# A change to a kernel

A Trainium2 kernel in Tile. Each change is traced through the code before it is run; then its result is given, and at the end why.

## The inputs

From the reference program:

~~~python
D_MODEL = 1024
BATCH = 1
SEQ = 512
DEPTH = 1
DEC_BATCH = 1
DEC_SEQ = 32
PAST_LEN = 512
CHUNK = 64
D_MIX = D_MODEL
RET_WIDTH = D_MIX // 2
RET_HEADS = 4
RET_DK = RET_WIDTH // RET_HEADS
RET_DV = RET_WIDTH // RET_HEADS
RET_ROPE_BASE = 10000.0
ATT_WIDTH = D_MIX - RET_WIDTH
ATT_HEADS = 8
ATT_DH = ATT_WIDTH // ATT_HEADS
ATT_ROT = ATT_DH // 4
IDX_HEADS = 8
IDX_DH = 64
IDX_ROT = IDX_DH // 4
TOPK_MAX = 256
ROPE_THETA = 500000.0
Q_BLOCK = 128
D_FF = 2816
LN_EPS = 1e-5
ALPHA = (2.0 * DEPTH) ** 0.25
BETA = (8.0 * DEPTH) ** -0.25
NEG = -1e30
IN_SIZES = (RET_WIDTH, RET_WIDTH, RET_HEADS * RET_DV, RET_HEADS * RET_DV,
            ATT_WIDTH, ATT_WIDTH, ATT_WIDTH, IDX_HEADS * IDX_DH, IDX_DH, IDX_HEADS)
IN_BETA = (1.0, 1.0, BETA, 1.0, 1.0, 1.0, BETA, 1.0, 1.0, 1.0)
D_IN = sum(IN_SIZES)
kernel_name = "hybrid_retention_dsa_streaming_encoder_step"
F32 = jnp.float32
_drawn_inputs = setup_inputs
def setup_inputs(seed: int = 0) -> dict:
    key = jax.random.key(seed)
    ks = jax.random.split(key, 32)
    nrm = jax.random.normal
    d_in_scale = jnp.asarray(np.concatenate([np.full((s,), b, np.float32) for s, b in zip(IN_SIZES, IN_BETA)]))
    return {
        'x_prompt': nrm(ks[0], (BATCH, SEQ, D_MODEL), F32),
        'x_sample': nrm(ks[1], (DEC_BATCH, DEC_SEQ, D_MODEL), F32),
        'c_prompt': nrm(ks[2], (BATCH, D_MODEL), F32),
        'c_sample': nrm(ks[3], (DEC_BATCH, D_MODEL), F32),
        'cache_k': nrm(ks[4], (DEPTH, DEC_BATCH, PAST_LEN, ATT_HEADS, ATT_DH), F32),
        'cache_v': nrm(ks[5], (DEPTH, DEC_BATCH, PAST_LEN, ATT_HEADS, ATT_DH), F32),
        'cache_idx_k': nrm(ks[6], (DEPTH, DEC_BATCH, PAST_LEN, IDX_DH), F32),
        'state_ret': nrm(ks[7], (DEPTH, DEC_BATCH, RET_HEADS, RET_DK, RET_DV), F32),
        'w_cond': nrm(ks[8], (DEPTH, D_MODEL, 9 * D_MODEL), F32) * (0.1 * D_MODEL ** -0.5),
        'b_cond': nrm(ks[9], (DEPTH, 9 * D_MODEL), F32) * 0.01,
        'ffn1_w_gate': nrm(ks[10], (DEPTH, D_MODEL, D_FF), F32) * D_MODEL ** -0.5,
        'ffn1_w_up': nrm(ks[11], (DEPTH, D_MODEL, D_FF), F32) * D_MODEL ** -0.5,
        'ffn1_w_down': nrm(ks[12], (DEPTH, D_FF, D_MODEL), F32) * (BETA * D_FF ** -0.5),
        'ln1_g': 1.0 + 0.02 * nrm(ks[13], (DEPTH, D_MODEL), F32),
        'ln1_b': 0.02 * nrm(ks[14], (DEPTH, D_MODEL), F32),
        'w_in': nrm(ks[15], (DEPTH, D_MODEL, D_IN), F32) * (D_MODEL ** -0.5) * d_in_scale,
        'w_out': nrm(ks[16], (DEPTH, D_MIX, D_MODEL), F32) * (BETA * D_MIX ** -0.5),
        'ln2_g': 1.0 + 0.02 * nrm(ks[17], (DEPTH, D_MODEL), F32),
        'ln2_b': 0.02 * nrm(ks[18], (DEPTH, D_MODEL), F32),
        'ffn2_w_gate': nrm(ks[19], (DEPTH, D_MODEL, D_FF), F32) * D_MODEL ** -0.5,
        'ffn2_w_up': nrm(ks[20], (DEPTH, D_MODEL, D_FF), F32) * D_MODEL ** -0.5,
        'ffn2_w_down': nrm(ks[21], (DEPTH, D_FF, D_MODEL), F32) * (BETA * D_FF ** -0.5),
        'ln3_g': 1.0 + 0.02 * nrm(ks[22], (DEPTH, D_MODEL), F32),
        'ln3_b': 0.02 * nrm(ks[23], (DEPTH, D_MODEL), F32),
    }
def setup_inputs(seed=0):
    import zlib
    import numpy as np
    out = dict(_drawn_inputs(seed))
    spreads = {}
    factors = {'ln2_g': 2.846, 'ln2_b': 2.875, 'ln3_g': 2.819, 'ln3_b': 2.91}
    for name, (base, spread) in spreads.items():
        noise = np.random.default_rng([zlib.crc32(name.encode()), seed]).standard_normal(out[name].shape)
        drawn = base * np.exp(spread * noise) if base else spread * noise
        out[name] = __import__('jax').numpy.asarray(drawn.astype(out[name].dtype))
    for name, factor in factors.items():
        out[name] = (out[name] * factor).astype(out[name].dtype)
    return out
~~~

## The kernel

This version passes the check below. Parts that the changes do not touch are left out, as marked.

~~~python
import math
from contextlib import ExitStack
import numpy as np
import concourse.bass as bass
import concourse.tile as tile
from concourse import mybir
from concourse._compat import with_exitstack
F32 = mybir.dt.float32
FR = mybir.dt.float32r
I32 = mybir.dt.int32
AF = mybir.ActivationFunctionType
ALU = mybir.AluOpType
NOSYNC = mybir.DependencyInfo(mybir.DependencyClass.NoSync, mybir.DependencyReason.DATA)
P = 128
D = 1024
ND = D // P
TP = 512
TS = 32
T = TP + TS
HT = T // 2
FF = 2816
NF = FF // P
ALPHA = 2.0 ** 0.25
EPS = 1e-5
NEG = -1e30
MARK = -3.4e38
GAM = [1.0 - 2.0 ** (-5.0 - h) for h in range(4)]
HALVES = ((0, HT), (HT, T))
SEGS = ((((0, HT), 0),), (((HT, TP), 0), ((TP, T), 1)))
DOWN_G = ((0, 8), (8, 15), (15, 22))
AHEAD = 2
@with_exitstack
def encoder_layer_kernel(ctx, tc, xT, cT, wc1, w_cond, b_condT, lnp, w_gu1, w_dn1, w_in, w_out, w_gu2, w_dn2,
                         ckT, cv, cikT, s0, cmat, ropes, dec, csm,
                         yT, akT, avT, ikT, st_p, st_s):
    nc = tc.nc
    ctx.enter_context(nc.allow_low_precision("operands are split exactly into two float32r parts"))
    const = ctx.enter_context(tc.tile_pool(name="const", bufs=1))
    up = ctx.enter_context(tc.tile_pool(name="up", bufs=34))
    wr = ctx.enter_context(tc.tile_pool(name="wr", bufs=3))
    wh = ctx.enter_context(tc.tile_pool(name="wh", bufs=4))
    sp = ctx.enter_context(tc.tile_pool(name="sp", bufs=4))
    sm = ctx.enter_context(tc.tile_pool(name="sm", bufs=4))
    pp = ctx.enter_context(tc.tile_pool(name="pp", bufs=4, space=bass.MemoryType.PSUM))
    def unit(name, dt=F32):
        return up.tile([P, 2, T], dt, name=name, tag="u")
    def scr(name, shape=None, dt=F32):
        return sp.tile(shape or [P, T], dt, name=name, tag="s", bufs=3)
    def half_scr(name, shape=None):
        return sp.tile(shape or [P, HT], F32, name=name, tag="t", bufs=4)
    def bank(tag, name):
        return pp.tile([P, 512], F32, name=name, tag=tag, bufs=dict(a=3, l=2, t=2, o=1)[tag])
    last = {}
    def ordered(kind, r):
        if kind in last:
            tc.add_manual_dep(r.ins, last[kind], NOSYNC, reason="order of issue")
        last[kind] = r.ins.name
    def load(*a):
        ordered("load", nc.sync.dma_start(*a))
    def mm(*a, **kw):
        ordered("pe", nc.tensor.matmul(*a, **kw))
    def turned(*a):
        ordered("pe", nc.tensor.transpose(*a))
# ... lines 64 to 66 left out
    def resume(job, base):
        n = next(job, None)
        if n is not None:
            jobs.append((base + n, job))
    def spawn(job):
        resume(job, now[0] + 1)
    def tick():
        now[0] += 1
        due = [j for t, j in jobs if t <= now[0]]
        jobs[:] = [x for x in jobs if x[0] > now[0]]
        for job in due:
            resume(job, now[0])
    c_sb = const.tile([P, ND, 2], F32, name="c_sb")
    load(c_sb, cT)
    cm = const.tile([P, 2 * P + 32], F32, name="cm")
    load(cm, cmat)
    ident, ones, e0 = cm[:, 0:P], cm[:, P:2 * P], cm[:, 2 * P:]
    bc = const.tile([P, 72], F32, name="bc")
    load(bc, b_condT)
    modT = const.tile([P, 2, 72], F32, name="modT")
    lp = const.tile([P, 6, ND], F32, name="lp")
    load(lp, lnp)
    cz = const.tile([P, ND, 32], F32, name="cz")
    nc.vector.memset(cz, 0.0)
    ct = const.tile([P, ND, 2], F32, name="ct")
    nc.scalar.activation(ct, c_sb, AF.Tanh, scale=0.5)
    nc.vector.tensor_scalar(ct, ct, 0.5, 0.5, op0=ALU.mult, op1=ALU.add)
    nc.vector.tensor_mul(cz[:, :, 0:2], ct, c_sb)
    def mod(r, m):
        return modT[:, r, 8 * m:8 * m + 8]
    def fetch_w(src, n, name):
        raw = wr.tile([P, ND, P], F32, name=f"wr_{name}", tag="wr")
        load(raw[:, :n, :], src)
        return raw
    def split_w(raw, n, name, lo_eng=None, pool=None, pin=False):
        if pool is None:
            hl = wh.tile([P, 2, ND, P], FR, name=f"wh_{name}", tag="wh")
            hi, lo = hl[:, 0], hl[:, 1]
        else:
            hi, lo = (pool.tile([P, ND, P], FR, name=f"wu_{name}", tag="u") for _ in range(2))
        c = nc.scalar.copy(hi[:, :n, :], raw[:, :n, :])
        if pin:
            tc.keep_in_program_order(c)
        (lo_eng or nc.gpsimd).tensor_tensor(lo[:, :n, :], raw[:, :n, :], hi[:, :n, :].bitcast(F32), op=ALU.subtract)
        return hi, lo
    def mm3(ps, hl, k, act, a, b, start, stop):
        hi, lo = hl
        mm(ps, hi[:, k, :], act[:, 0, a:b], start=start, stop=False)
        mm(ps, hi[:, k, :], act[:, 1, a:b], start=False, stop=False)
        mm(ps, lo[:, k, :], act[:, 0, a:b], start=False, stop=stop)
    stream = []
    split = []
    def ensure(n):
        while len(split) < n and stream:
            src, cnt, kw = stream.pop(0)
            split.append(split_w(fetch_w(src, cnt, "w"), cnt, "w", **kw))
    def next_w():
        ensure(1 + AHEAD)
        return split.pop(0)
    def queue_w(src, n=ND, **kw):
        stream.append((src, n, kw))
    def new_h(name):
        return [unit(f"{name}{d}", FR) for d in range(ND)]
    def k_outer(accs, act, i, step=2):
        a, b = HALVES[i]
        for k in range(ND):
            for hl, ps in accs:
                mm3(ps, hl, k, act[k], a, b, k == 0, k == ND - 1)
            if k % step == step - 1:
                tick()
    def ffn_mm(st, h, which, i):
        hls, banks = st
        if hls[which] is None:
            hls[which] = next_w()
        a, b = HALVES[i]
        ps = bank("a" if which == 0 else "lt"[i], f"gu{which}_{i}")[:, :HT]
        for k in range(ND):
            mm3(ps, hls[which], k, h[k], a, b, k == 0, k == ND - 1)
        banks[which, i] = ps
        tick()
    def ffn_act(st, hid, i):
        a, b = HALVES[i]
        pg, pu = st[1][0, i], st[1][1, i]
        t = half_scr("tnh")
        nc.scalar.activation(t, pg, AF.Tanh, scale=0.5)
        nc.vector.scalar_tensor_tensor(t, t, 1.0, pg, op0=ALU.add, op1=ALU.mult)
        nc.vector.tensor_tensor(t, t, pu, op=ALU.mult)
        nc.scalar.copy(hid[:, 0, a:b], t)
        nc.vector.tensor_tensor(hid[:, 1, a:b], t, hid[:, 0, a:b].bitcast(F32), op=ALU.subtract)
    def ffn_up(h, hid):
        st = [None, None], {}
        for which in range(2):
            for i in range(2):
                ffn_mm(st, h, which, i)
        for i in range(2):
            ffn_act(st, hid, i)
    def xv(xr, d):
        return xr[d // 2][:, d % 2, :]
    def proj_residual(act, xr, coef, order, finish, need=()):
        last = order[-1][2] - 1
        hls, banks, left = {}, {}, {}
        Q = scr("Q", [P, 2, HT])
        S = scr("S", [P, 2, HT])
        def shift(i):
# ... lines 171 to 174 left out
            pr = sp.tile([P, HT], FR, name="shr", tag="t", bufs=4)
# ... lines 176 to 182 left out
            for j in range(4):
                nc.vector.tensor_tensor(xr[j][:, :, a:b], xr[j][:, :, a:b], cb, op=ALU.subtract)
            for j in range(2):
                for e in range(2):
                    xe = xr[j][:, e, a:b]
                    if j + e == 0:
                        nc.scalar.activation(Q[:, i], xe, AF.Square)
                    else:
                        t = half_scr("sq")
                        nc.scalar.activation(t, xe, AF.Square)
# ... lines 193 to 199 left out
        waiting = [[], []]
        def gather(d, i):
            a, b = HALVES[i]
            x = xv(xr, d)
            t = half_scr("sq")
            nc.scalar.activation(t, x[:, a:b], AF.Square)
            nc.vector.tensor_add(S[:, i], S[:, i], x[:, a:b])
            nc.vector.tensor_add(Q[:, i], Q[:, i], t)
        for d, k0, k1, i in order:
# ... lines 209 to 216 left out
            ps = banks[d, i]
            for k in range(k0, k1):
                hl, e = hls[d, k]
                mm3(ps[:, :HT], hl, e, act[k], a, b, k == 0, k == last)
            if k1 - 1 < last:
                tick()
                continue
            x = xv(xr, d)
            for (sa, sb), r in SEGS[i]:
                nc.vector.scalar_tensor_tensor(x[:, sa:sb], ps[:, sa - a:sb - a], coef[r][:, d:d + 1], x[:, sa:sb],
                                               op0=ALU.mult, op1=ALU.add)
            if d == 3:
                spawn(shift(i))
            if d > 3:
                if waiting[i] is None:
                    gather(d, i)
                else:
                    waiting[i].append(d)
            if d == 7:
                spawn(finish(i, S, Q))
            tick()
    def ln_half(xr, S, Q, i):
        a, b = HALVES[i]
        pm = bank("t", "pm")
        mm(pm[:, :HT], ones, S[:, i], start=True, stop=True)
        pv = bank("t", "pv")
        mm(pv[:, :HT], ones, Q[:, i], start=True, stop=True)
        v, z = half_scr("lnv"), half_scr("lnz")
        y = sp.tile([P, HT], F32, name="lny", tag="rs", bufs=2)
        nc.scalar.activation(z, pm[:, :HT], AF.Square)
        nc.vector.scalar_tensor_tensor(v, pv[:, :HT], EPS, z, op0=ALU.add, op1=ALU.subtract)
        rsqrt(v, y, z)
        m = half_scr("lnm")
        nc.scalar.copy(m, pm[:, :HT])
        mean = m.unsqueeze(1).to_broadcast([P, 2, HT])
        for j in range(4):
            nc.gpsimd.tensor_tensor(xr[j][:, :, a:b], xr[j][:, :, a:b], mean, op=ALU.subtract)
        return y
    def rsqrt(v, y, z):
        yi = y.bitcast(I32)
        nc.vector.tensor_scalar(yi, v.bitcast(I32), 1, None, op0=ALU.logical_shift_right)
        nc.vector.tensor_scalar(yi, yi, -1, 0x5F3759DF, op0=ALU.mult, op1=ALU.add)
        for _ in range(3):
            nc.vector.scalar_tensor_tensor(z, y, -0.5, y, op0=ALU.mult, op1=ALU.mult)
            nc.vector.tensor_tensor(z, z, v, op=ALU.mult)
            nc.vector.scalar_tensor_tensor(y, z, 1.5, y, op0=ALU.add, op1=ALU.mult)
    def ln_to_h(xr, G, B, name):
        hn = []
        rs = [None, None]
        def finish(i, S, Q):
            yield 1
            rs[i] = ln_half(xr, S, Q, i)
            if i == 0:
                yield 3
                ensure(4)
                hn.extend(new_h(name))
            a0 = HALVES[i][0]
            for d in range(ND):
                x, h = xv(xr, d), hn[d]
                t = half_scr("ht")
                for (a, b), r in SEGS[i]:
                    u = t[:, a - a0:b - a0]
                    nc.vector.scalar_tensor_tensor(u, x[:, a:b], G[r][:, d:d + 1], rs[i][:, a - a0:b - a0],
                                                   op0=ALU.mult, op1=ALU.mult)
                    nc.scalar.activation(h[:, 0, a:b], u, AF.Identity, bias=B[r][:, d:d + 1])
                    nc.vector.scalar_tensor_tensor(h[:, 1, a:b], u, B[r][:, d:d + 1], h[:, 0, a:b].bitcast(F32),
                                                   op0=ALU.add, op1=ALU.subtract)
        return hn, rs, finish
    def residual_next(xr, rs, al, j):
        for i, (a, b) in enumerate(HALVES):
            rb = rs[i].unsqueeze(1).to_broadcast([P, 2, HT])
            tc.keep_in_program_order(nc.gpsimd.tensor_tensor(xr[j][:, :, a:b], xr[j][:, :, a:b], rb, op=ALU.mult))
        for d in (2 * j, 2 * j + 1):
            tc.keep_in_program_order(nc.scalar.activation(xv(xr, d), xv(xr, d), AF.Identity, bias=al[1][:, d:d + 1],
                                                          scale=al[0][:, d:d + 1]))
    def small(name):
        return const.tile([P, ND], F32, name=name)
    def mod_consts(n, msh, msc, lg, lb):
        G, B = [], []
        for r in range(2):
            g, bb = small(f"G{n}{r}"), small(f"B{n}{r}")
            nc.vector.tensor_scalar(g, mod(r, msc), 1.0, None, op0=ALU.add)
            nc.vector.tensor_mul(bb, g, lb)
            nc.vector.tensor_add(bb, bb, mod(r, msh))
            nc.vector.tensor_mul(g, g, lg)
            G.append(g)
            B.append(bb)
        return G, B
    def gate_coef(n, m, c):
        out = []
        for r in range(2):
            g = small(f"C{n}{r}")
            nc.vector.tensor_scalar(g, mod(r, m), c, c, op0=ALU.mult, op1=ALU.add)
            out.append(g)
        return out
    def alpha_ln(n, lg, lb):
        ag, ab = small(f"ag{n}"), small(f"ab{n}")
        nc.vector.tensor_scalar(ag, lg, ALPHA, None, op0=ALU.mult)
        nc.vector.tensor_scalar(ab, lb, ALPHA, None, op0=ALU.mult)
        return ag, ab
    DN = [(d, *g, i) for d in range(6) for g in DOWN_G for i in range(2)]
    DN += [(6, 0, 8, 0), (6, 0, 8, 1), (6, 8, 15, 0), (6, 8, 15, 1), (6, 15, 22, 0)]
    DN += [(7, *g, 0) for g in DOWN_G] + [(6, 15, 22, 1)] + [(7, *g, 1) for g in DOWN_G]
    OUT = [(d, 0, 8, i) for i in range(2) for d in range(ND)]
    def queue_ffn(w_gu, w_dn, f0):
        for f in range(f0, NF):
            for which in range(2):
                queue_w(w_gu[f, which])
        for d in range(ND):
            for k0, k1 in DOWN_G:
                queue_w(w_dn[d][:, k0:k1, :], k1 - k0)
    queue_ffn(w_gu1, w_dn1, 2)
    for c in range(4):
        queue_w(w_in[c], lo_eng=nc.gpsimd if c else nc.vector, pool=up)
    for c in [4] + [17 + hh + 4 * j for hh in range(4) for j in range(3)] + [
            5 + c + 4 * j for c in range(4) for j in range(3)] + [29, 30, 31, 32]:
        queue_w(w_in[c])
    for d in range(ND):
        queue_w(w_out[d], lo_eng=nc.vector if d % 2 else None, pool=up if d > 3 else None)
    queue_ffn(w_gu2, w_dn2, 0)
    xr = [unit(f"xr{j}") for j in range(4)]
    h = new_h("h1_")
    g1 = const.tile([P, 2, ND], F32, name="g1")
    sts = [([None, None], {}) for _ in range(2)]
    ACC = ((0, 0, 0, "a"), (0, 0, 1, "a"), (0, 1, 0, "a"), (0, 1, 1, "o"), (1, 0, 0, "t"), (1, 0, 1, "t"))
    done = [0] * len(ACC)
    def catch_up(n, top):
        f, which, i, tag = ACC[n]
        hls, banks = sts[f]
        a, b = HALVES[i]
        if top > done[n] and done[n] == 0:
            banks[which, i] = bank(tag, "gu_e")[:, :HT]
        while done[n] < top:
            k = done[n]
            mm3(banks[which, i], hls[which], k, h[k], a, b, k == 0, k == ND - 1)
            done[n] += 1
    wcs, raws = [], []
    for d in range(ND):
        for q in range(2):
            wcs.append(up.tile([P, 4, 256], F32, name="wc1", tag="u"))
            load(wcs[-1], wc1[d, q])
        if d % 2 == 0:
            load(xr[d // 2], xT[d:d + 2].rearrange("d p t -> p d t"))
        if d in (0, 1, 2, 7):
            raws.append(fetch_w(w_gu1[len(raws) // 2, len(raws) % 2], ND, "gu_e"))
    for d in range(ND):
# ... lines 363 to 371 left out
        if d in (0, 1, 2, 7):
            n = min(d, 3)
            sts[n // 2][0][n % 2] = split_w(raws[n], ND, "gu_e", nc.vector if n in (1, 2) else None,
                                             up if n < 2 else None, True)
        me = half_scr("me", [P, P])
        nc.scalar.copy(me, pc[:, 0:P])
# ... lines 378 to 387 left out
        for i in range(2):
            for (a, b), r in SEGS[i]:
                sc, sh = g1[:, r, d:d + 1], modT[:, r, d:d + 1]
                nc.scalar.activation(h[d][:, 0, a:b], x[:, a:b], AF.Identity, bias=sh, scale=sc)
                f = half_scr("hf")[:, :b - a]
                nc.vector.tensor_scalar(f, x[:, a:b], sc, sh, op0=ALU.mult, op1=ALU.add)
                nc.vector.tensor_tensor(h[d][:, 1, a:b], f, h[d][:, 0, a:b].bitcast(F32), op=ALU.subtract)
        for n in range(2):
            catch_up(n, d)
    for top in (ND - 1, ND):
        for n in range(len(ACC)):
            catch_up(n, top)
    ensure(AHEAD)
    onesr = const.tile([P, P], FR, name="onesr")
    nc.vector.tensor_scalar(onesr, ones, 2.0, None, op0=ALU.mult)
    def cond_done(m, acc):
        yield 3
        pc = bank("o", "cc")
        for j in range(2):
            for r in range(2):
                g = 2 * j + r
                mm(pc[32 * g:32 * g + 32, :], e0, acc[r][:, 512 * j:512 * j + 512], start=True,
                   stop=True, tile_position=(0, 32 * g), skip_group_check=True)
        me = scr("mec", [P, 512])
        nc.scalar.copy(me, pc)
        yield 1
        pt = bank("t", "cct")
        for t in range(4):
            turned(pt[:, t * P:(t + 1) * P], me[:, t * P:(t + 1) * P], ident)
        v = pt.rearrange("p (t j r z) -> p r j t z", t=4, j=2, z=32)[:, :, :, :, 0]
        for r in range(2):
            nc.vector.tensor_tensor(modT[:, r, 8 * m:8 * m + 8].rearrange("p (j t) -> p j t", t=4), v[:, r],
                                    bc[:, 8 * m:8 * m + 8].rearrange("p (j t) -> p j t", t=4), op=ALU.add)
    def cond():
        for m in range(2, 9):
            acc = [up.tile([P, 1024], F32, name=f"ca{m}_{r}", tag="u") for r in range(2)]
            for d in range(ND):
                w = up.tile([P, 1024], F32, name=f"wc{m}_{d}", tag="u")
                load(w, w_cond[d * P:(d + 1) * P, 1024 * m:1024 * m + 1024])
                for r in range(2):
                    c = cz[:, d, r:r + 1]
                    if d == 0:
                        nc.vector.tensor_scalar(acc[r], w, c, None, op0=ALU.mult)
                    else:
                        nc.vector.scalar_tensor_tensor(acc[r], w, c, acc[r], op0=ALU.mult, op1=ALU.add)
                yield 1
            spawn(cond_done(m, acc))
    hid = []
    for f in range(NF):
        hid.append(unit("hid", FR))
        if f < 2:
            if f == 1:
                for i in range(2):
                    ffn_mm(sts[1], h, 1, i)
            for i in range(2):
                ffn_act(sts[f], hid[f], i)
        else:
            ffn_up(h, hid[f])
        if f == 1:
            for j in range(4):
                nc.gpsimd.tensor_scalar(xr[j], xr[j], ALPHA, 0.0, op0=ALU.mult, op1=ALU.add)
            spawn(cond())
    C1 = gate_coef(1, 2, 0.25)
    al1 = alpha_ln(1, lp[:, 0, :], lp[:, 1, :])
    al2 = alpha_ln(2, lp[:, 2, :], lp[:, 3, :])
    G2, B2 = mod_consts(2, 3, 4, lp[:, 0, :], lp[:, 1, :])
    h, rs, fin = ln_to_h(xr, G2, B2, "h2_")
    proj_residual(hid, xr, C1, DN, fin)
    C2 = gate_coef(2, 5, 1.0)
    C3 = gate_coef(3, 8, 0.25)
    G3, B3 = mod_consts(3, 6, 7, lp[:, 2, :], lp[:, 3, :])
    xd = nc.dram_tensor("x_spill", [4, P, 2 * T], F32, kind="Internal").ap()
    def project(evac):
        hl = next_w()
        for i, (a, b) in enumerate(HALVES):
            ps = bank("a", "in")[:, :HT]
            for k in range(ND):
                mm3(ps, hl, k, h[k], a, b, k == 0, k == ND - 1)
            evac(ps, a, b)
            tick()
    SWAP = list(range(32))
    for q_ in range(8):
        SWAP[q_], SWAP[q_ + 8] = q_ + 8, q_
    def taken(name):
        zs = unit(name)
        def evac(ps, a, b):
            nc.scalar.copy(zs[:, 0, a:b], ps)
        return zs, evac
    def rope_partial(zs, out):
        z, sw = zs[:, 0, :], zs[:, 1, :]
        nc.vector.stream_shuffle(sw, z, SWAP)
        nc.gpsimd.tensor_mul(sw, sw, tabA[:, 1, :])
        nc.vector.tensor_mul(out, z, tabA[:, 0, :])
        nc.vector.tensor_add(out, out, sw)
    def project_partial(out):
        zs, evac = taken("zs")
        project(evac)
        rope_partial(zs, out)
    def project_full(out):
        sw = scr("sw")
        def evac(ps, a, b):
            nc.scalar.copy(sw[0:64, a:b], ps[64:128])
            nc.scalar.copy(sw[64:128, a:b], ps[0:64])
            nc.vector.tensor_mul(out[:, a:b], ps, tabR[:, 0, a:b])
        project(evac)
        nc.gpsimd.tensor_mul(sw, sw, tabR[:, 1, :])
        nc.vector.tensor_add(out, out, sw)
    def other(s):
        return slice(64 - 64 * s, 128 - 64 * s)
    def own(s):
        return slice(64 * s, 64 * s + 64)
    def stack(dst, src, s):
        nc.scalar.copy(dst[own(s)], src[own(s)])
        nc.vector.tensor_tensor(dst[other(s)], src[own(s)], dst[own(s)].bitcast(F32), op=ALU.subtract)
    def spread(hi, lo, src, s):
        nc.scalar.copy(hi[own(s)], src[own(s)])
        nc.scalar.copy(hi[other(s)], src[own(s)])
        nc.gpsimd.tensor_tensor(lo[own(s)], src[own(s)], hi[own(s)].bitcast(F32), op=ALU.subtract)
        nc.vector.tensor_tensor(lo[other(s)], src[own(s)], hi[own(s)].bitcast(F32), op=ALU.subtract)
    hls = [next_w() for c in range(4)]
    misc = unit("misc")
    cs = misc[:, 0, 0:276]
    load(cs, csm)
    gk = cs[:, 0:16]
    gks = cs[:, 16:20]
    gq = cs[:, 20:148]
    sel = cs[:, 148:276]
    iqz = misc[:, 0, 288:544]
    nc.gpsimd.memset(iqz, 0.0)
    cik = misc[:, 1, 0:512]
    load(cik, cikT)
    tabA, tabR = unit("tabA"), unit("tabR")
    load(tabA, ropes[0])
    ix = unit("ix")
    ikd = ix[:, 0, :]
    zss, evs = zip(*[taken("zs") for _ in range(4)])
    for i, (a, b) in enumerate(HALVES):
        for c0 in (0, 2):
# ... lines 526 to 533 left out
    ISC = (8.0 ** -0.5) * (64.0 ** -0.5)
    nc.sync.dma_start(ikT, ikd[0:64, :])
    nc.scalar.copy(ikd[64:128, TP:T], ikd[0:64, TP:T])
    iks = unit("iks", FR)
    spread(iks[:, 0, 0:TP], iks[:, 1, 0:TP], ikd[:, 0:TP], 0)
    def head_weights():
        yield 0
        piw = bank("t", "piw")
        for t in range(4):
            turned(piw[:, t * P:(t + 1) * P], z[:, t * P:(t + 1) * P], ident)
        nc.vector.tensor_scalar(iw, piw.rearrange("p (t f) -> p t f", t=4)[:, :, 64:72], ISC, None, op0=ALU.mult)
        piw = bank("t", "piws")
        turned(piw[0:32, 0:P], z[:, TP:T], ident)
        for hh in range(8):
            j = hh % 4
            nc.vector.tensor_scalar(iws[32 * j:32 * j + 32, hh // 4:hh // 4 + 1], piw[0:32, 64 + hh:65 + hh], ISC,
                                    None, op0=ALU.mult)
    spawn(head_weights())
    iq = []
    def index_query(c, zs):
        q = scr("iqf")
        rope_partial(zs, q)
        st = unit("iqs", FR)
        for s in range(2):
            hh = 2 * c + s
            stack(st[:, s, 0:TP], q[:, 0:TP], s)
            nc.gpsimd.tensor_copy(iqz[own(s), 32 * hh:32 * hh + 32], q[own(s), TP:T])
        iq.append(st)
    for c in range(3):
# ... lines 563 to 565 left out
    index_query(3, zs4)
    wk = [unit("wk0"), unit("wk1")]
    wkv = wk[1].rearrange("p a t -> p (a t)")
    work = {0: wkv[:, 896:1024], 1: wk[0][:, 1, 0:256], 2: wkv[:, 0:384], 3: wkv[:, 384:896],
            's': wk[0][:, 0, :]}
    def indexer():
        nc.vector.memset(work[0], 0.0)
        nc.vector.memset(work[0][0:64, 64:128], NEG)
        flags.add(("mask", 0))
        yield 2
        for t in range(1, 4):
            L = P * (t + 1)
            acc = work[t]
            for hh in range(8):
                ps = bank("l", "isc")
                lq = iq[hh // 2][:, hh % 2, t * P:(t + 1) * P]
                mm(ps[:, :L], lq, iks[:, 0, 0:L], start=True, stop=False)
                mm(ps[:, :L], lq, iks[:, 1, 0:L], start=False, stop=True)
                rl = scr("rl")
                nc.scalar.activation(rl[:, :L], ps[:, :L], AF.Relu)
                if hh == 0:
                    nc.vector.tensor_scalar(acc, rl[:, :L], iw[:, t, hh:hh + 1], None, op0=ALU.mult)
                else:
                    nc.vector.scalar_tensor_tensor(acc, rl[:, :L], iw[:, t, hh:hh + 1], acc, op0=ALU.mult,
                                                   op1=ALU.add)
                if hh % 2:
                    yield 1
            nc.vector.memset(acc[0:64, L - 64:L], NEG)
            flags.add(("score", t))
            if t == 1:
                spawn(topk())
        psA, psB = bank("a", "iss"), bank("o", "iss2")
        for g in range(2):
            ps, p2 = bank("l", "isg"), bank("l", "isg2")
            lq = iqz[:, 128 * g:128 * g + 128]
            mm(ps, lq, cik, start=True, stop=True)
            mm(p2[:, 0:32], lq, ikd[:, TP:T], start=True, stop=True)
            rl = scr("rls")
            nc.vector.tensor_scalar(rl[:, 0:512], ps, 0.0, iws[:, g:g + 1], op0=ALU.max, op1=ALU.mult)
            nc.vector.tensor_scalar(rl[:, 512:544], p2[:, 0:32], 0.0, iws[:, g:g + 1], op0=ALU.max, op1=ALU.mult)
            yield 1
            mm(psA, sel, rl[:, 0:512], start=(g == 0), stop=(g == 1))
            mm(psB[:, 0:32], sel, rl[:, 512:544], start=(g == 0), stop=(g == 1))
        nc.scalar.copy(work['s'][:, 0:512], psA)
        nc.scalar.copy(work['s'][:, 512:544], psB[:, 0:32])
        flags.add(("score", 's'))
    def topk():
        for t, rate in ((1, 4), (2, 3), (3, 2), ('s', 2)):
            while ("score", t) not in flags:
                yield 1
            w = work[t]
            for n in range(17 if t == 's' else 16):
                m8 = sm.tile([P, 8], F32, name="m8", tag="m8")
                nc.vector.max(m8, w)
                nc.vector.match_replace(w, in_to_replace=m8, in_values=w, imm_value=MARK)
                if n % rate == rate - 1:
                    yield 1
            nc.vector.tensor_scalar(w, w, -3.3e38, NEG, op0=ALU.is_gt, op1=ALU.mult)
            if t != 's':
                L = P * (t + 1)
                nc.vector.memset(w[0:64, L - 64:L], NEG)
            flags.add(("mask", t))
    spawn(indexer())
    def spill():
        yield 8
        for j in range(4):
            residual_next(xr, rs, al1, j)
            yield 1
            nc.sync.dma_start(xd[j], xr[j].rearrange("p a t -> p (a t)"))
    spawn(spill())
    def value_chunk(V, vsm, out, flag):
        z = scr("vz")
        def evac(ps, a, b):
            nc.scalar.copy(z[:, a:b], ps)
        def turn():
            yield 1
            pt = bank("t", "vt")
            for t in range(4):
                turned(pt[:, t * P:(t + 1) * P], z[:, t * P:(t + 1) * P], ident)
            nc.scalar.copy(V, pt)
            pt = bank("t", "vts")
            turned(pt[0:32, 0:P], z[:, TP:T], ident)
            nc.vector.tensor_copy(vsm, pt[0:32, 0:P])
            yield 1
            flags.add(flag)
        project(evac)
        if out is not None:
            nc.sync.dma_start(out, z)
        spawn(turn())
    def wait_for(*need):
        while not flags.issuperset(need):
            yield 1
    load(tabR, ropes[1])
    ret = [unit(f"ret{j}") for j in range(2)]
    def retention(hh):
        qk = unit("rqk")
        q, k = qk[:, 0, :], qk[:, 1, :]
        project_full(q)
        Dm = unit("Dm")
        load(Dm[:, 0, 0:512], dec[hh])
        Dh = Dm[:, 0, 0:512]
        S0 = Dm[:, 1, 0:128]
        load(S0, s0[hh])
        so, so2 = Dm[:, 1, 128:256], Dm[:, 1, 256:384]
        ss, qs = Dm[:, 1, 384:416], Dm[:, 1, 416:448]
        nc.gpsimd.tensor_mul(qs, q[:, TP:T], gq[:, 32 * hh:32 * hh + 32])
        project_full(k)
        sa, sb = unit("rsA"), unit("rsB")
        sT = [sa[:, 0, 0:512], sa[:, 1, 0:384], sb[:, 0, 0:256], sa[:, 1, 384:512]]
        on = sb[:, 1, 0:512]
        on2 = sb[:, 0, 256:384]
        ks = sb[:, 0, 384:512]
        vu = unit("rv")
        V = vu[:, 0, 0:512]
        vsm = vu[0:32, 1, 0:P]
# ... lines 681 to 683 left out
        def side():
            yield 1
            for mt in range(4):
                if mt == 2:
                    yield 1
                n = TP - mt * P
                ps = bank("l", "rs")
                mm(ps[:, :n], k[:, mt * P:(mt + 1) * P], q[:, mt * P:TP], start=True, stop=True)
                nc.vector.tensor_mul(sT[mt], ps[:, :n], Dh[:, :n])
# ... lines 693 to 699 left out
            for mt in range(3):
                nc.scalar.activation(kt[:, mt * P:(mt + 1) * P], pk[:, mt * P:(mt + 1) * P], AF.Copy,
                                     scale=gk[:, 4 * hh + mt:4 * hh + mt + 1])
            yield from wait_for(("V", hh))
            po = bank("a", "ro")
# ... lines 705 to 716 left out
            turned(pk[0:32, P:2 * P], k[:, TP:T], ident)
            nc.scalar.activation(kt3, pk[:, 0:P], AF.Copy, scale=gk[:, 4 * hh + 3:4 * hh + 4])
            nc.scalar.activation(ks[0:32], pk[0:32, P:2 * P], AF.Copy, scale=gks[0:32, hh:hh + 1])
            yield 1
            pst = bank("l", "rst")
            for mt in range(4):
                mm(pst[:, 0:P], kt[:, mt * P:(mt + 1) * P] if mt < 3 else kt3,
                   V[:, mt * P:(mt + 1) * P], start=(mt == 0), stop=(mt == 3))
            nc.scalar.copy(so, pst[:, 0:P])
            nc.sync.dma_start(st_p[hh], so)
            ps2 = bank("l", "rst2")
            mm(ps2[:, 0:P], ks[0:32], vsm, start=True, stop=True)
            nc.vector.scalar_tensor_tensor(so2, S0, GAM[hh] ** 32, ps2[:, 0:P], op0=ALU.mult, op1=ALU.add)
            nc.sync.dma_start(st_s[hh], so2)
            yield 2
            pt = bank("t", "rot")
            for nt in range(4):
                turned(pt[:, nt * P:(nt + 1) * P], on[:, nt * P:(nt + 1) * P], ident)
            nc.scalar.activation(rt[:, 0:TP], pt, AF.Copy, scale=0.5)
            pt2 = bank("t", "rot2")
            turned(pt2[:, 0:32], on2[0:32], ident[0:32, 0:32])
            nc.scalar.activation(rt[:, TP:T], pt2[:, 0:32], AF.Copy, scale=0.5)
            flags.add(("ret", hh))
        spawn(side())
        value_chunk(V, vsm, None, ("V", hh))
    def head_norm(src, dst, n, rows):
        stt = sm.tile([P, 4, 6], F32, name="bst", tag="bst")
        mv = sm.tile([P, 4, 2], F32, name="bmv", tag="bmv")
        for j in range(n):
            nc.vector.bn_stats(stt[:rows, j, :], src[:, j, :])
            nc.vector.bn_aggr(mv[:rows, j, :], stt[:rows, j, :])
        w = sm.tile([P, 3, 4], F32, name="hnw", tag="hnw")
        nc.vector.tensor_scalar(w[:rows, 0, 0:n], mv[:rows, 0:n, 1], EPS, None, op0=ALU.add)
        rsqrt(w[:rows, 0, 0:n], w[:rows, 1, 0:n], w[:rows, 2, 0:n])
        for j in range(n):
            nc.vector.tensor_scalar(dst[:, j, :], src[:, j, :], mv[:rows, j, 0:1], w[:rows, 1, j:j + 1],
                                    op0=ALU.subtract, op1=ALU.mult)
    def softmax_rows(Pt, mx):
        nm = sm.tile([P, 1], F32, name="nm", tag="nm")
        nc.vector.tensor_scalar(nm, mx, -0.125, None, op0=ALU.mult)
        l = sm.tile([P, 1], F32, name="l", tag="l")
        nc.scalar.activation(Pt, Pt, AF.Exp, bias=nm, scale=0.125, accum_out=l)
        rl = sm.tile([P, 1], F32, name="rl", tag="rl")
        nc.vector.reciprocal(rl, l)
        nc.scalar.activation(Pt, Pt, AF.Copy, scale=rl)
    def masked(Pt, ps, bias, mx):
        nc.vector.tensor_tensor_reduce(out=Pt, in0=ps, in1=bias, scale=1.0, scalar=-3.0e38, op0=ALU.add, op1=ALU.max,
                                       accum_out=mx)
    Vs, stacks = {}, {}
    def pair_inputs(c):
        qk = unit("aqk")
        k, q = qk[:, 0, :], qk[:, 1, :]
        st = [unit("aqs", FR), unit("akh", FR), unit("akl", FR)]
        V = unit("aV")
        project_partial(k)
        nc.sync.dma_start(akT[c], k)
        for s in range(2):
            spread(st[1][:, s, 0:TP], st[2][:, s, 0:TP], k[:, 0:TP], s)
        kn = V[:, 1, 64:96]
        nc.gpsimd.tensor_copy(kn, k[:, TP:T])
        project_partial(q)
        for s in range(2):
            stack(st[0][:, s, 0:TP], q[:, 0:TP], s)
        qz = V[:, 1, 0:64]
        nc.gpsimd.memset(qz, 0.0)
        for s in range(2):
            nc.gpsimd.tensor_copy(qz[own(s), 32 * s:32 * s + 32], q[own(s), TP:T])
        Vs[c] = V
        stacks[c] = st
        value_chunk(V[:, 0, 0:512], V[0:32, 1, 128:256], avT[c], ("pair", c))
    mixed = {}
    def mixed_part(m, src, a, b):
        nc.scalar.copy(mixed[m][:, 0, a:b], src)
        nc.vector.tensor_tensor(mixed[m][:, 1, a:b], src, mixed[m][:, 0, a:b].bitcast(F32), op=ALU.subtract)
    def sample_attention(g):
        yield from wait_for(("mask", 's'), ("pair", 2 * g + 1), ("att", 2 * g + 1))
        ck = unit("ck")
        load(ck[:, :, 0:512], ckT[2 * g:2 * g + 2].rearrange("c p t -> p c t"))
        cvt = up.tile([P, 4, 256], F32, name="cvt", tag="u")
        load(cvt, cv[g])
        yield 1
        ps, p2 = bank("l", "sl"), bank("l", "sl2")
        for j in range(4):
            c = 2 * g + j // 2
            lq = Vs[c][:, 1, 32 * (j % 2):32 * (j % 2) + 32]
            mm(ps[32 * j:32 * j + 32, :], lq, ck[:, j // 2, 0:512], start=True, stop=True, tile_position=(0, 32 * j),
               skip_group_check=True)
            mm(p2[32 * j:32 * j + 32, 0:32], lq, Vs[c][:, 1, 64:96], start=True, stop=True,
               tile_position=(0, 32 * j), skip_group_check=True)
        pu = unit("Psu")
        Pt = pu[:, 0, :]
        mx = sm.tile([P, 2], F32, name="mx2", tag="mx2")
        masked(Pt[:, 0:512], ps, work['s'][:, 0:512], mx[:, 0:1])
        masked(Pt[:, 512:544], p2[:, 0:32], work['s'][:, 512:544], mx[:, 1:2])
        m = sm.tile([P, 1], F32, name="mxs", tag="mx")
        nc.vector.tensor_max(m, mx[:, 0:1], mx[:, 1:2])
        softmax_rows(Pt, m)
        yield 2
        pt, pt2 = bank("t", "spt"), bank("t", "spt2")
        for t in range(4):
            turned(pt[:, t * P:(t + 1) * P], Pt[:, t * P:(t + 1) * P], ident)
        turned(pt2[0:32, 0:P], Pt[:, 512:544], ident)
        PT = pu[:, 1, 0:512]
        nc.scalar.copy(PT, pt)
        PT2 = half_scr("PsT2", [P, P])
        nc.scalar.copy(PT2[0:32], pt2[0:32, 0:P])
        yield 1
        po = bank("l", "spo")
        for j in range(4):
            hh = 4 * g + j
            pc = po[64 * (j % 2):64 * (j % 2) + 64, 32 * (j // 2):32 * (j // 2) + 32]
            for t in range(4):
                mm(pc, cvt[:, t, 64 * j:64 * j + 64], PT[:, t * P + 32 * j:t * P + 32 * j + 32], start=(t == 0),
                   stop=False, skip_group_check=True)
            v = Vs[hh // 2][0:32, 1, 128 + 64 * (j % 2):192 + 64 * (j % 2)]
            mm(pc, v, PT2[0:32, 32 * j:32 * j + 32], start=False, stop=True, skip_group_check=True)
        for e in range(2):
            mixed_part(4 + 2 * g + e, po[:, 32 * e:32 * e + 32], TP, T)
        flags.add(("sample", g))
    def attention():
        tiles = [(c, t) for c in range(4) for t in range(4)]
        pipe = [None] * 3
        pus, outs = {}, {}
        def logits(c, t):
            L = P * (t + 1)
            qs, kh, kl = stacks[c]
            for s in range(2):
# ... lines 844 to 846 left out
                mm(ps[:, :L], lq, kl[:, s, 0:L], start=False, stop=True)
                pu = unit("Pu")
                mx = sm.tile([P, 1], F32, name="mx", tag="mx")
                masked(pu[:, 0, :L], ps[:, :L], work[t], mx)
                softmax_rows(pu[:, 0, :L], mx)
                pus[c, t, s] = pu
        def turn(c, t):
            L = P * (t + 1)
            for s in range(2):
                pu = pus[c, t, s]
                pt = bank("t", "pt")
                for kt in range(t + 1):
                    turned(pt[:, kt * P:(kt + 1) * P], pu[:, 0, kt * P:(kt + 1) * P], ident)
                nc.scalar.copy(pu[:, 1, :L], pt[:, :L])
        def values(c, t):
            if t == 0:
                outs[c] = bank("o", "po")
                mixed[4 + c] = unit("mx", FR)
            po, V = outs[c], Vs[c][:, 0, 0:512]
            for s in range(2):
                pu = pus[c, t, s]
                for kt in range(t + 1):
                    mm(po[own(s), t * P:(t + 1) * P], V[:, kt * P + 64 * s:kt * P + 64 * s + 64],
                       pu[:, 1, kt * P:(kt + 1) * P], start=(kt == 0), stop=(kt == t), skip_group_check=True)
            if t == 2:
                mixed_part(4 + c, po[:, 0:3 * P], 0, 3 * P)
                flags.add(("att0", c))
            if t == 3:
                mixed_part(4 + c, po[:, 3 * P:TP], 3 * P, TP)
                flags.add(("att", c))
        while tiles or any(pipe):
            item = None
            if tiles and flags.issuperset([("pair", tiles[0][0]), ("mask", tiles[0][1])]):
                item = tiles.pop(0)
            if pipe[2]:
                values(*pipe[2])
            if pipe[1]:
                turn(*pipe[1])
            if item:
                logits(*item)
            pipe = [item] + pipe[:2]
            yield 1
    for hh in range(4):
        retention(hh)
    spawn(attention())
    for g in range(2):
        spawn(sample_attention(g))
    for c in range(4):
        pair_inputs(c)
    for hh in range(4):
        mixed[hh] = unit("mx", FR)
        assert ("ret", hh) in flags
        rt = ret[hh // 2][:, hh % 2, :]
        def gated(ps, a, b):
            t = half_scr("rgt")
            nc.scalar.activation(t, ps, AF.Tanh, scale=0.5)
            nc.vector.scalar_tensor_tensor(t, t, 1.0, ps, op0=ALU.add, op1=ALU.mult)
            nc.vector.tensor_mul(t, t, rt[:, a:b])
            mixed_part(hh, t, a, b)
        project(gated)
    while ("att0", 3) not in flags:
        tick()
    xr = [unit(f"xq{j}") for j in range(4)]
    for j in range(4):
        load(xr[j].rearrange("p a t -> p (a t)"), xd[j])
    h, rs, fin = ln_to_h(xr, G3, B3, "h3_")
    proj_residual(mixed, xr, C2, OUT, fin, [("sample", 1)])
    hid = [unit("hid", FR), unit("hid", FR)]
    sts = [([next_w(), next_w()], {}) for f in range(2)]
    for i in range(2):
        for f in range(2):
            for which in range(2):
                sts[f][1][which, i] = bank(("aaao", "llaa")[i][2 * f + which], "gu_e")[:, :HT]
        k_outer([(sts[f][0][w], sts[f][1][w, i]) for f in range(2) for w in range(2)], h, i)
        for f in range(2):
            ffn_act(sts[f], hid[f], i)
    def residual():
        yield 2
        for j in range(4):
            residual_next(xr, rs, al2, j)
            yield 1
    spawn(residual())
    for f in range(2, NF):
        hid.append(unit("hid", FR))
        ffn_up(h, hid[f])
    def finish_out(i, S, Q):
        a, b = HALVES[i]
        if i == 0:
            yield 1
        y = ln_half(xr, S, Q, i)
        for d in range(ND):
            x = xv(xr, d)[:, a:b]
            nc.vector.scalar_tensor_tensor(x, x, lp[:, 4, d:d + 1], y, op0=ALU.mult, op1=ALU.mult)
            nc.scalar.activation(x, x, AF.Identity, bias=lp[:, 5, d:d + 1])
            nc.sync.dma_start(yT[d][:, a:b], x)
    proj_residual(hid, xr, C3, DN, finish_out)
    while jobs:
        tick()
_OUTS = [((ND, P, T), "float32"), ((4, P, T), "float32"), ((4, P, T), "float32"), ((64, T), "float32"),
# ... lines 946 to 950 left out
    def cs(rot, base):
        inv = (f(1.0) / (f(base) ** (np.arange(0, rot, 2, dtype=f) / f(rot)))).astype(f)
        ang = pos[:, None] * inv[None, :]
        return np.cos(ang).T, np.sin(ang).T
# ... lines 955 to 980 left out
def _in_columns():
    r = np.arange
    ik, iw = r(4096, 4160), r(4160, 4168)
    cols = [np.concatenate([ik, iw, ik[:56]])]
    for base in (3584, 2560, 2048, 3072, 0, 512, 1024, 1536):
        cols += [r(base + P * c, base + P * c + P) for c in range(4)]
    return cols
def kernel(x_prompt, x_sample, c_prompt, c_sample, cache_k, cache_v, cache_idx_k, state_ret,
# ... lines 989 to 992 left out
    A = np.asarray
    cmat, dec, csm = _consts()
    def blocks(w):
        w = A(w)
        k, n = w.shape[0] // P, w.shape[1] // P
        return w.reshape(k, P, n, P).transpose(2, 1, 0, 3)
    def gate_up(g, u):
        return np.stack([blocks(g[0]), blocks(u[0])], axis=1)
# ... lines 1001 to 1022 left out
    for name, a in ins.items():
        a = np.ascontiguousarray(a)
        arrays[f"in_{name}"] = a
        args.append(nc.dram_tensor(f"in_{name}", a.shape, mybir.dt.from_np(a.dtype), kind="ExternalInput").ap())
    for i, (shape, dtype) in enumerate(_OUTS):
        args.append(nc.dram_tensor(f"out_{i}", shape, mybir.dt.from_np(np.dtype(dtype)), kind="ExternalOutput").ap())
# ... lines 1029 to 1040 left out
~~~

## The check

Each version is built for the chip and then run in the instruction-level simulator with its race detector on. The run must end, and the outputs must be finite and agree with the reference within bounds. A version can fail by a data race, a semaphore race, a deadlock, NaN or inf, wrong values, a read of memory that it has not written, or a refusal by the build. The simulator fills memory that was never written with NaN and refuses most reads of bytes that still belong to an earlier tile. Tile gives a tile its slot at its first write; tiles of one tag take their slots in the order in which the code first writes them, while other ready work may be reordered; a deadlock over slots is found when the kernel is built.

## Change 1, to the kernel above

~~~diff
--- before.py
+++ after.py
@@ -28,7 +28,7 @@
 HALVES = ((0, HT), (HT, T))
 SEGS = ((((0, HT), 0),), (((HT, TP), 0), ((TP, T), 1)))
 DOWN_G = ((0, 8), (8, 15), (15, 22))
-AHEAD = 2
+AHEAD = 3
 @with_exitstack
 def encoder_layer_kernel(ctx, tc, xT, cT, wc1, w_cond, b_condT, lnp, w_gu1, w_dn1, w_in, w_out, w_gu2, w_dn2,
                          ckT, cv, cikT, s0, cmat, ropes, dec, csm,
@@ -491,7 +491,7 @@
             nc.vector.tensor_mul(out[:, a:b], ps, tabR[:, 0, a:b])
         project(evac)
         nc.gpsimd.tensor_mul(sw, sw, tabR[:, 1, :])
-        nc.vector.tensor_add(out, out, sw)
+        nc.gpsimd.tensor_add(out, out, sw)
     def other(s):
         return slice(64 - 64 * s, 128 - 64 * s)
     def own(s):
@@ -610,7 +610,7 @@
         nc.scalar.copy(work['s'][:, 512:544], psB[:, 0:32])
         flags.add(("score", 's'))
     def topk():
-        for t, rate in ((1, 4), (2, 3), (3, 2), ('s', 2)):
+        for t, rate in ((1, 2), (2, 2), (3, 2), ('s', 1)):
             while ("score", t) not in flags:
                 yield 1
             w = work[t]
@@ -627,10 +627,8 @@
             flags.add(("mask", t))
     spawn(indexer())
     def spill():
-        yield 8
+        yield 0
         for j in range(4):
-            residual_next(xr, rs, al1, j)
-            yield 1
             nc.sync.dma_start(xd[j], xr[j].rearrange("p a t -> p (a t)"))
     spawn(spill())
     def value_chunk(V, vsm, out, flag):
@@ -748,9 +746,11 @@
         w = sm.tile([P, 3, 4], F32, name="hnw", tag="hnw")
         nc.vector.tensor_scalar(w[:rows, 0, 0:n], mv[:rows, 0:n, 1], EPS, None, op0=ALU.add)
         rsqrt(w[:rows, 0, 0:n], w[:rows, 1, 0:n], w[:rows, 2, 0:n])
+        nc.vector.scalar_tensor_tensor(w[:rows, 2, 0:n], mv[:rows, 0:n, 0], -1.0, w[:rows, 1, 0:n], op0=ALU.mult,
+                                       op1=ALU.mult)
         for j in range(n):
-            nc.vector.tensor_scalar(dst[:, j, :], src[:, j, :], mv[:rows, j, 0:1], w[:rows, 1, j:j + 1],
-                                    op0=ALU.subtract, op1=ALU.mult)
+            nc.scalar.activation(dst[:, j, :], src[:, j, :], AF.Identity, bias=w[:rows, 2, j:j + 1],
+                                 scale=w[:rows, 1, j:j + 1])
     def softmax_rows(Pt, mx):
         nm = sm.tile([P, 1], F32, name="nm", tag="nm")
         nc.vector.tensor_scalar(nm, mx, -0.125, None, op0=ALU.mult)
@@ -893,8 +893,19 @@
         spawn(sample_attention(g))
     for c in range(4):
         pair_inputs(c)
+    def reload():
+        for j in range(4):
+            load(xr[j].rearrange("p a t -> p (a t)"), xd[j])
+        yield 3
+        for j in range(4):
+            residual_next(xr, rs1, al1, j)
+            yield 1
+    rs1 = rs
     for hh in range(4):
         mixed[hh] = unit("mx", FR)
+        if hh == 1:
+            xr = [unit(f"xq{j}") for j in range(4)]
+            spawn(reload())
         assert ("ret", hh) in flags
         rt = ret[hh // 2][:, hh % 2, :]
         def gated(ps, a, b):
@@ -906,9 +917,6 @@
         project(gated)
     while ("att0", 3) not in flags:
         tick()
-    xr = [unit(f"xq{j}") for j in range(4)]
-    for j in range(4):
-        load(xr[j].rearrange("p a t -> p (a t)"), xd[j])
     h, rs, fin = ln_to_h(xr, G3, B3, "h3_")
     proj_residual(mixed, xr, C2, OUT, fin, [("sample", 1)])
     hid = [unit("hid", FR), unit("hid", FR)]
~~~

### Trace

1. The hunks, in order.
- `AHEAD = 3`: `next_w` calls `ensure(4)`, and the prologue calls `ensure(3)`. This touches tags "wr" (3 slots), "wh" (4 slots) and "u" (34 slots).
- `project_full`: the last add moves to GpSimd; operands `out` (tag "u") and `sw` (tag "s").
- `topk` rates: only the yield counts change.
- `spill`: starts earlier and stores `xr` without `residual_next`.
- `head_norm`: `w[:, 2]` = -mean·rstd, then ScalarE Identity with pointer bias and scale.
- `reload`: the "xq" units are loaded at hh == 1 of the gate loop and `residual_next(xr, rs1, al1, j)` runs afterwards. This touches tag "rs" (2 slots) and tag "u".
- The later load of `xr` is removed.

2. Tag "wh" in the prologue. `split_w(raws[n], ..., up if n < 2 else None, True)` puts n = 2, 3 in "wh": call them A (gate, f=1) and B (up, f=1). `ensure(3)` adds W0, W1, W2, which makes five tiles for four slots. W2 needs A released. A is read by `catch_up` 4 and 5, which are traced before `ensure`. Their banks are two "t" banks, and nothing of W2 feeds them. A frees and W2 proceeds.

3. FFN1 steady state. At f=1, `ffn_mm(sts[1], h, 1, i)` uses B with `hls[which]` already set.
- f=2, which=0: `ensure(4)` adds W3 and pops W0. W3 needs B's slot, and B's matmuls are traced earlier.
- which=1: W4 is added and W1 popped. W4 needs W0's slot; both halves of W0 are already traced.
- A middle trip has the same form: Wn+3 takes the slot of Wn-1. Live tiles are the popped one plus three, which is four.
- "wr": each raw is released by its own split, and that split waits only on earlier matmuls.
Single-holder phases fit exactly.

4. Does the down projection hold two weights at once? The fetch lines of `proj_residual` (209 to 216) are left out. The printed key `hls[d, k]` shows that weights are kept per d and reused across halves. The printed `DN` tail runs (6,0,8,0), (6,0,8,1), (6,8,15,0), (6,8,15,1), (6,15,22,0), (7,g,0)×3, (6,15,22,1), (7,g,1)×3.
- Call X = (6,15-22) and Y0, Y1, Y2 = the groups of d=7. At (7,15,22,0), X, Y0, Y1 and Y2 all still have a second half pending, so all four "wh" slots are held.
- Anything prefetched before then must go elsewhere or be allowed to wait.

5. FFN1 tail. After Y2 the stream holds `w_in[0..3]` with `pool=up`, then `w_in[4]` in "wh".
- Pop X: the split holds Y0, Y1, Y2.
- Pop Y0 adds I0, pop Y1 adds I1, pop Y2 adds I2, all in "u".
- `ensure(4)` in `finish` adds I3, also in "u".
No fifth "wh" tile appears here. In the FFN2 tail the stream is empty after Y2, so the same holds there.

6. Mixer. `hls = [next_w() for c in range(4)]` pops I0..I3 and adds `w_in[4]` and three more "wh" tiles, four in all at the last pop. All earlier "wh" tiles are finished by then. `project` afterwards holds one weight at a time, as in step 3.

7. Output projection. `OUT` runs d = 0..7 for half 0, then d = 0..7 for half 1. The queue holds one entry per d, so all eight weights stay live through half 1. `pool=up if d > 3 else None` puts O0..O3 in "wh", filling all four slots until (0,0,8,1). The next stream entries are FFN2's G0, G1, … in "wh".
- With AHEAD=3, pop O4 leaves O5, O6, O7; pop O5 adds G0; pop O6 adds G1; pop O7 adds G2.
- With AHEAD=2, pop O6 already added G0 and pop O7 added G1.
- G0's first write is traced while O0..O3 are live, so it must wait for the half-1 matmuls of O0. Those need nothing from G0, and its ScalarE copy is not pinned, so other ready work may pass it.
- "wr": G0..G2 take three raw slots. O7's raw was fetched earlier in tag order, so nothing of `OUT` is blocked.
- Loads are chained by `ordered("load")`. `ck` and `cvt` loads may follow G2's load, but G2's raw slot comes from O7's raw, which is released by a split into "u". That split depends on room in "u", taken up in step 10.

8. FFN2 start: `sts = [([next_w(), next_w()], {}) for f in range(2)]` holds G0..G3, four slots, while G4..G6 are traced as prefetch. G4 waits for the `k_outer` matmuls, which are traced later and depend only on G0..G3 and `h`. Raw loads G4..G6 fill the three "wr" slots; G3's raw precedes them. No load inside `k_outer` is needed. This wait resolves.

9. Tag "rs" (`bufs=2`). `rs1` holds both LN1 `y` tiles until the last `residual_next` in `reload`.
- Spawn at hh=1 runs `yield 0` of nothing here: `resume` executes the loads at once, and `yield 3` schedules base now+1+3.
- Ticks: two per `project`, so hh=1..3 give six. j=0 runs at tick 4, j=1 at tick 5, j=2 at tick 6, and j=3 at tick 7.
- Tick 7 comes from `while ("att0", 3) not in flags: tick()` if that loop runs. Otherwise it comes from the first tick of `proj_residual`, after d=0, which touches only xr[0]; j=3 covers d=6,7, and `shift` comes at d=3. Order holds either way.
- The LN2 `y` tiles are written after d=7, once `rs1` is released.
- `xr` is rebound in the kernel's scope before `reload` reads it. `spill` finishes long before the rebind.
- The spill reads `xr` after `ln_half` has subtracted the mean. Both `finish` jobs are traced before `spill` runs, since the projection at lines 526 to 533 needs `h`, and those lines are left out. The arithmetic is the same, only deferred.

10. Tag "u" near the gate loop's end.
- h 8, xq 4, mixed up to 8, ret 2, Vs 4, stacks of pair 3 three, wk 2, Pu up to 6, ck/cvt/Psu 3. That totals 40 at the upper bound, against 34.
- O4 (two tiles) is now split at the pop for hh=3's gate: that pop leaves O0..O2, so O4 comes later, at pop O1. This corrects the earlier placement; O4 lands after `h` is released.
- The four xq tiles now overlap `h`, which they did not before. Tiles are first written in code order, so a full pool blocks on releases, which must come from work that does not itself wait for the blocked tile.
- Vs 0 and 1 and the first sample group may be finished by then, which gives about h 8 + xq 4 + mixed 7 + ret 2 + Vs 2–4 + stacks 3 + wk 2 + Pu 4–6 = 32–36. The exact timing depends on the slower `topk` and on lines left out.

11. Remaining hunks. The GpSimd add has SBUF operands only and the same partitions. `head_norm` computes x·rstd − mean·rstd. `rsqrt` is finished with `z` before it is overwritten, and ScalarE can read PSUM. The moved GpSimd and ScalarE work, under `keep_in_program_order`, also needs the data of the xq loads, so a blocked xq slot also holds up that work.

12. Weighing. No arithmetic fault, race or illegal operand was found. The open risk is slot exhaustion: "u" at 32–36 of 34 with xq live early, and the slower `topk` delaying attention into that window, while "wh" runs with no spare slot. The forecast is a slot deadlock found at build, probable but not proven by the printed lines.

Verdict before the run: it deadlocks (chance of passing: 40 in 100).

### Result

The version deadlocked.

~~~text
DeadlockException: Deadlock detected!
Tile Pu_8615 (needed by I-8617, InstCustomDveAnt from kernel.py::763) is waiting for a slot of tag 'u' of pool 'up' (bufs=34); all of that tag's slots are held by Psu_8489, Pu_8456, Pu_8469, Pu_8536, Pu_8549, aV_6770, aV_7122, aV_7490, aV_7888, akh_7886, akl_7887, aqs_7885, cvt_8396, h2_0_4846, h2_1_4847, h2_2_4848, h2_3_4849, h2_4_4850, h2_5_4851, h2_6_4852, h2_7_4853, mx_7445, mx_7843, mx_8241, mx_8282, mx_8398, mx_8559, ret1_5362, wk0_5356, wk1_5357, xq0_8399, xq1_8400, xq2_8401, xq3_8402.
Tile spo_8673 (needed by I-8674, InstMatmult from kernel.py::61) is waiting for a slot of tag 'l' of pool 'pp' (bufs=2); all of that tag's slots are held by lg_8612, lg_8625.
Tile wh_w_8850 (needed by I-8851, InstTensorCopy from kernel.py::107) is waiting for a slot of tag 'wh' of pool 'wh' (bufs=4); all of that tag's slots are held by wh_w_8285, wh_w_8409, wh_w_8562, wh_w_8739.
If the tiles on a line above must be live at the same time, raise bufs= for their tag or give some of them another tag.
  line 1037, in kernel: with tile.TileContext(nc) as tc:
~~~

## Trying a fix

Step 10 found it: Pu_8615 wants a 35th slot of `u`, while xq0_8399 to xq3_8402 stand beside h2_0 to h2_7. The `spo` and `wh` lines follow from it. The repair must start `reload` after sample group 0, yet rescale each `xr[j]` before `OUT` uses it.

~~~diff
--- before.py
+++ after.py
@@ -897,5 +897,5 @@
         for j in range(4):
             load(xr[j].rearrange("p a t -> p (a t)"), xd[j])
-        yield 3
+        yield 0
         for j in range(4):
             residual_next(xr, rs1, al1, j)
@@ -904,5 +904,5 @@
     for hh in range(4):
         mixed[hh] = unit("mx", FR)
-        if hh == 1:
+        if hh == 3:
             xr = [unit(f"xq{j}") for j in range(4)]
             spawn(reload())
~~~

Without xq the listed holders are 30, and two more Pu make 32. At hh == 3, sample group 0 has likely returned four slots, so six Pu and four xq give about 32 and `mixed[3]` 33. `residual_next` runs at both gate ticks and after d=0 and d=1, before d=4 and d=6 use their units. The risks are this thin margin in `u`, pinned work behind late loads, and a hidden wait in `wh`. Chance of passing: 77 in 100.

The patched version passed the check.

The run confirms that the patched version builds and passes; it was not run on a chip. It does not test either changed line alone, nor the slot counts. The patch cures the fault for the check. It gives up the two earlier gates as overlap for `reload`. "The repair must start `reload` after sample group 0" is too strong: any repair that leaves room in `u` would do, and the `topk` rates are another place.

## Why change 1 failed

The deciding rule is in the code: `ordered("pe", ...)` chains every matmul and transpose in trace order. The `masked` that should first write the blocked tile is also the last reader of a bank of tag "l", so the "spo" matmul has no bank. The PE work that would free Psu, cvt, the older Pu tiles and h2 stands at or behind that matmul. The wait is circular and stops the build.

Before the change `xr` was loaded after the gate loop. The old `topk` rates gave 25 yields where the new ones give 41, which moves ("mask", 's') and with it `sample_attention(0)` later. The patched version keeps the new rates, so they do not close the cycle without the early xq.

On a chip. The build stops while the instructions are being ordered, so no program exists and nothing reaches a chip.

The trace in hindsight. The forecast was right, and step 10 decided it. The trace never closed the cycle through the two "l" banks and the matmul chain.

Step 6 is false: "four in all at the last pop". Popping I0 adds nothing, and I1, I2 and I3 add one each, so three "wh" tiles.

Step 10's guess that "Vs 0 and 1 and the first sample group may be finished" is settled against it: all four aV, cvt and Psu hold slots, with 6 mx and 1 ret rather than 7 and 2. Step 12's "wh" concern is only a consequence; the patched version keeps `AHEAD = 3`. Steps 4 and 9 rested in part on left-out lines.

To carry over. When a change allocates tiles of a shared tag earlier or alters the yield counts that gate a job, count ticks to see which jobs now overlap and list the tag's live tiles at that point. If the tag is full, check whether the work that would release a slot waits, directly or through an order of issue such as the chain of matmuls here, on the blocked tile.
